# Per-half 32×32-block transposes through DRAM, now also used for the differential heads and the second layer's input, with the slot schedule retimed and a longer warm-up

A Trainium2 kernel in Tile, reviewed for correctness before it was run.

## The reference

~~~python
import math
import jax, jax.numpy as jnp
from jax import lax
import numpy as np
D_MODEL = 2048
BATCH = 1
SEQ = 256
DEPTH = 2
HEAD_DIM = 128
ROPE_THETA = 10000.0
NORM_EPS = 1e-6
A_HEADS = 8
A_WIDTH = A_HEADS * HEAD_DIM
DIL_CONFIGS = ((128, 1), (512, 4), (2048, 16))
B_HEADS = 4
B_VDIM = 2 * HEAD_DIM
B_WIDTH = B_HEADS * B_VDIM
Q_BLOCK = 128
C_HEADS = D_MODEL // HEAD_DIM
C_WIDTH = C_HEADS * HEAD_DIM
MOBA_BLOCK = 256
MOBA_TOPK = 3
MOBA_Q_CHUNK = 16
AB_IN = 3 * A_WIDTH + 3 * B_WIDTH + (A_WIDTH + B_WIDTH)
C_IN = 4 * C_WIDTH
N_AB = (DEPTH + 1) // 2
N_C = DEPTH // 2
kernel_name = "hybrid_dilated_diff_moba_gated"
def _rmsnorm(x, g):
    x32 = x.astype(jnp.float32)
    y = x32 * lax.rsqrt(jnp.mean(x32 * x32, axis=-1, keepdims=True) + NORM_EPS)
    return y * g.astype(jnp.float32)
def _rope(t, pos):
    dh = t.shape[-1]
    inv = 1.0 / (ROPE_THETA ** (jnp.arange(0, dh, 2, dtype=jnp.float32) / dh))
    ang = pos.astype(jnp.float32)[:, None] * inv[None, :]
    cos = jnp.concatenate([jnp.cos(ang), jnp.cos(ang)], axis=-1)
    sin = jnp.concatenate([jnp.sin(ang), jnp.sin(ang)], axis=-1)
    x1, x2 = jnp.split(t, 2, axis=-1)
    rot = jnp.concatenate([-x2, x1], axis=-1)
    return t * cos + rot * sin
def _heads(t, n_heads):
    b, s, w = t.shape
    return t.reshape(b, s, n_heads, w // n_heads).transpose(0, 2, 1, 3)
def _merge(t):
    b, h, s, d = t.shape
    return t.transpose(0, 2, 1, 3).reshape(b, s, h * d)
def _dilated_group(q, k, v, dil, nback):
    B, H, S, Dh = q.shape
    blk = nback
    L = -(-S // dil)
    L = -(-L // blk) * blk
    Sp = L * dil
    nb = L // blk
    pad = ((0, 0), (0, 0), (0, Sp - S), (0, 0))
    def split(t):
        t = jnp.pad(t, pad).reshape(B, H, L, dil, Dh).transpose(0, 1, 3, 2, 4)
        return t.reshape(B, H, dil, nb, blk, Dh)
    def with_prev(t):
        prev = jnp.pad(t[:, :, :, :-1], ((0, 0), (0, 0), (0, 0), (1, 0), (0, 0), (0, 0)))
        return jnp.concatenate([prev, t], axis=4)
    qs = split(q)
    kk = with_prev(split(k))
    vv = with_prev(split(v))
    s = jnp.einsum('bhrnid,bhrnjd->bhrnij', qs, kk) * (Dh ** -0.5)
    nbi = jnp.arange(nb)[:, None, None]
    i = jnp.arange(blk)[None, :, None]
    j = jnp.arange(2 * blk)[None, None, :]
    rel = blk + i - j
    kidx = (nbi - 1) * blk + j
    mask = (rel >= 0) & (rel <= nback) & (kidx >= 0)
    s = jnp.where(mask, s, -jnp.inf)
    m = jnp.max(s, axis=-1, keepdims=True)
    p = jnp.exp(s - m)
    den = jnp.sum(p, axis=-1, keepdims=True)
    o = jnp.einsum('bhrnij,bhrnjd->bhrnid', p, vv) / den
    lse = m + jnp.log(den)
    def unsplit(t):
        c = t.shape[-1]
        t = t.reshape(B, H, dil, L, c).transpose(0, 1, 3, 2, 4).reshape(B, H, Sp, c)
        return t[:, :, :S]
    return unsplit(o), unsplit(lse)
def _dilated_mixture(q, k, v):
    outs, lses = [], []
    for window, dil in DIL_CONFIGS:
        o, lse = _dilated_group(q, k, v, dil, window // dil)
        outs.append(o)
        lses.append(lse)
    w = jax.nn.softmax(jnp.stack(lses, axis=0), axis=0)
    return jnp.sum(w * jnp.stack(outs, axis=0), axis=0)
def _diff_attention(q1, q2, k1, k2, v, lam):
    B, H, S, Dh = q1.shape
    scale = Dh ** -0.5
    kpos = jnp.arange(S)
    def blk(c):
        start = c * Q_BLOCK
        qa = lax.dynamic_slice_in_dim(q1, start, Q_BLOCK, axis=2)
        qb = lax.dynamic_slice_in_dim(q2, start, Q_BLOCK, axis=2)
        qpos = start + jnp.arange(Q_BLOCK)
        mask = kpos[None, :] <= qpos[:, None]
        p1 = jax.nn.softmax(jnp.where(mask, jnp.einsum('bhid,bhjd->bhij', qa, k1) * scale, -jnp.inf), axis=-1)
        p2 = jax.nn.softmax(jnp.where(mask, jnp.einsum('bhid,bhjd->bhij', qb, k2) * scale, -jnp.inf), axis=-1)
        return jnp.einsum('bhij,bhjd->bhid', p1 - lam * p2, v)
    o = lax.map(blk, jnp.arange(S // Q_BLOCK))
    return o.transpose(1, 2, 0, 3, 4).reshape(B, H, S, v.shape[-1])
def _moba_attention(q, k, v):
    B, H, S, Dh = q.shape
    scale = Dh ** -0.5
    nb = -(-S // MOBA_BLOCK)
    Sp = nb * MOBA_BLOCK
    pad = ((0, 0), (0, 0), (0, Sp - S), (0, 0))
    q, k, v = jnp.pad(q, pad), jnp.pad(k, pad), jnp.pad(v, pad)
    kb = k.reshape(B, H, nb, MOBA_BLOCK, Dh)
    vb = v.reshape(B, H, nb, MOBA_BLOCK, Dh)
    n_sel = min(MOBA_TOPK, nb - 1)
    if n_sel > 0:
        kmean = jnp.mean(kb, axis=3)
        gate = jnp.einsum('bhsd,bhnd->bhsn', q, kmean)
        qblk = jnp.arange(Sp) // MOBA_BLOCK
        past = jnp.arange(nb)[None, :] < qblk[:, None]
        gate = jnp.where(past, gate, -jnp.inf)
        top_vals, top_idx = lax.top_k(gate, n_sel)
        top_valid = jnp.isfinite(top_vals)
    bi = jnp.arange(B)[:, None, None, None]
    hi = jnp.arange(H)[None, :, None, None]
    def step(c):
        start = c * MOBA_Q_CHUNK
        qc = lax.dynamic_slice_in_dim(q, start, MOBA_Q_CHUNK, axis=2)
        b_own = start // MOBA_BLOCK
        ko = lax.dynamic_index_in_dim(kb, b_own, axis=2, keepdims=False)
        vo = lax.dynamic_index_in_dim(vb, b_own, axis=2, keepdims=False)
        qpos = start + jnp.arange(MOBA_Q_CHUNK)
        kpos = b_own * MOBA_BLOCK + jnp.arange(MOBA_BLOCK)
        s_own = jnp.einsum('bhid,bhjd->bhij', qc, ko) * scale
        s_own = jnp.where(kpos[None, :] <= qpos[:, None], s_own, -jnp.inf)
        if n_sel == 0:
            p = jax.nn.softmax(s_own, axis=-1)
            return jnp.einsum('bhij,bhjd->bhid', p, vo)
        ic = lax.dynamic_slice_in_dim(top_idx, start, MOBA_Q_CHUNK, axis=2)
        vc = lax.dynamic_slice_in_dim(top_valid, start, MOBA_Q_CHUNK, axis=2)
        kg = kb[bi, hi, ic]
        vg = vb[bi, hi, ic]
        s_sel = jnp.einsum('bhid,bhikjd->bhikj', qc, kg) * scale
        s_sel = jnp.where(vc[..., None], s_sel, -jnp.inf)
        s_all = jnp.concatenate([s_own, s_sel.reshape(B, H, MOBA_Q_CHUNK, n_sel * MOBA_BLOCK)], axis=-1)
        p = jax.nn.softmax(s_all, axis=-1)
        p_own = p[..., :MOBA_BLOCK]
        p_sel = p[..., MOBA_BLOCK:].reshape(B, H, MOBA_Q_CHUNK, n_sel, MOBA_BLOCK)
        return jnp.einsum('bhij,bhjd->bhid', p_own, vo) + jnp.einsum('bhikj,bhikjd->bhid', p_sel, vg)
    o = lax.map(step, jnp.arange(Sp // MOBA_Q_CHUNK))
    o = o.transpose(1, 2, 0, 3, 4).reshape(B, H, Sp, Dh)
    return o[:, :, :S]
def _layer_ab(x, norm_g, w_in, w_out, lam_vec, subln_g, layer_idx, pos):
    h = jnp.matmul(_rmsnorm(x, norm_g).astype(x.dtype), w_in).astype(jnp.float32)
    cuts = np.cumsum([A_WIDTH, A_WIDTH, A_WIDTH, B_WIDTH, B_WIDTH, B_WIDTH]).tolist()
    aq, ak, av, bq, bk, bv, z = jnp.split(h, cuts, axis=-1)
    ya = _dilated_mixture(_rope(_heads(aq, A_HEADS), pos), _rope(_heads(ak, A_HEADS), pos), _heads(av, A_HEADS))
    ya = _merge(ya)
    Bn, S = x.shape[0], x.shape[1]
    bq = _rope(bq.reshape(Bn, S, B_HEADS, 2, HEAD_DIM).transpose(0, 2, 3, 1, 4), pos)
    bk = _rope(bk.reshape(Bn, S, B_HEADS, 2, HEAD_DIM).transpose(0, 2, 3, 1, 4), pos)
    bv = _heads(bv, B_HEADS)
    lam_vec = lam_vec.astype(jnp.float32)
    lam_init = 0.8 - 0.6 * math.exp(-0.3 * layer_idx)
    lam = jnp.exp(jnp.sum(lam_vec[0] * lam_vec[1])) - jnp.exp(jnp.sum(lam_vec[2] * lam_vec[3])) + lam_init
    yb = _diff_attention(bq[:, :, 0], bq[:, :, 1], bk[:, :, 0], bk[:, :, 1], bv, lam)
    yb = _rmsnorm(yb, subln_g) * (1.0 - lam_init)
    yb = _merge(yb)
    y = jnp.concatenate([ya, yb], axis=-1) * jax.nn.silu(z)
    return x + jnp.matmul(y.astype(x.dtype), w_out)
def _layer_c(x, norm_g, w_in, w_out, pos):
    h = jnp.matmul(_rmsnorm(x, norm_g).astype(x.dtype), w_in).astype(jnp.float32)
    cq, ck, cv, z = jnp.split(h, [C_WIDTH, 2 * C_WIDTH, 3 * C_WIDTH], axis=-1)
    yc = _moba_attention(_rope(_heads(cq, C_HEADS), pos), _rope(_heads(ck, C_HEADS), pos), _heads(cv, C_HEADS))
    y = _merge(yc) * jax.nn.silu(z)
    return x + jnp.matmul(y.astype(x.dtype), w_out)
def setup_inputs(seed: int = 0) -> dict:
    key = jax.random.key(seed)
    ks = jax.random.split(key, 10)
    f32 = jnp.float32
    x = jax.random.normal(ks[0], (BATCH, SEQ, D_MODEL), f32)
    norm_ab = 1.0 + 0.02 * jax.random.normal(ks[1], (N_AB, D_MODEL), f32)
    w_in_ab = jax.random.normal(ks[2], (N_AB, D_MODEL, AB_IN), f32) * D_MODEL ** -0.5
    w_out_ab = jax.random.normal(ks[3], (N_AB, A_WIDTH + B_WIDTH, D_MODEL), f32) * (A_WIDTH + B_WIDTH) ** -0.5
    lam_ab = 0.1 * jax.random.normal(ks[4], (N_AB, 4, HEAD_DIM), f32)
    subln_ab = 1.0 + 0.02 * jax.random.normal(ks[5], (N_AB, B_VDIM), f32)
    norm_c = 1.0 + 0.02 * jax.random.normal(ks[6], (N_C, D_MODEL), f32)
    w_in_c = jax.random.normal(ks[7], (N_C, D_MODEL, C_IN), f32) * D_MODEL ** -0.5
    w_out_c = jax.random.normal(ks[8], (N_C, C_WIDTH, D_MODEL), f32) * C_WIDTH ** -0.5
    final_norm = 1.0 + 0.02 * jax.random.normal(ks[9], (D_MODEL,), f32)
    return {"x": x, "norm_ab": norm_ab, "w_in_ab": w_in_ab, "w_out_ab": w_out_ab,
            "lam_ab": lam_ab, "subln_ab": subln_ab, "norm_c": norm_c, "w_in_c": w_in_c,
            "w_out_c": w_out_c, "final_norm": final_norm}
def reference(x, norm_ab, w_in_ab, w_out_ab, lam_ab, subln_ab, norm_c, w_in_c, w_out_c, final_norm):
    pos = jnp.arange(x.shape[1], dtype=jnp.int32)
    h = x
    for i in range(DEPTH):
        j = i // 2
        if i % 2 == 0:
            h = _layer_ab(h, norm_ab[j], w_in_ab[j], w_out_ab[j], lam_ab[j], subln_ab[j], i, pos)
        else:
            h = _layer_c(h, norm_c[j], w_in_c[j], w_out_c[j], pos)
    return _rmsnorm(h, final_norm).astype(x.dtype)
_drawn_inputs = setup_inputs
def setup_inputs(seed=0):
    import zlib
    import numpy as np
    out = dict(_drawn_inputs(seed))
    spreads = {}
    factors = {'norm_ab': 4.14, 'subln_ab': 8.0, 'norm_c': 8.0, 'final_norm': 2.788}
    for name, (base, spread) in spreads.items():
        noise = np.random.default_rng([zlib.crc32(name.encode()), seed]).standard_normal(out[name].shape)
        drawn = base * np.exp(spread * noise) if base else spread * noise
        out[name] = __import__('jax').numpy.asarray(drawn.astype(out[name].dtype))
    for name, factor in factors.items():
        out[name] = (out[name] * factor).astype(out[name].dtype)
    return out
~~~

## The kernel before

This version passed the check below.

~~~python
import math
from contextlib import ExitStack
import concourse.bass as bass
import concourse.tile as tile
from concourse import mybir
from concourse._compat import with_exitstack
F32 = mybir.dt.float32
F32R = mybir.dt.float32r
AF = mybir.ActivationFunctionType
ALU = mybir.AluOpType
AX = mybir.AxisListType
PSUM = bass.MemoryType.PSUM
P = 128
S = 256
D = 2048
KT = D // P
CW = 512
HD = 128
EPS = 1e-6
SCALE = HD ** -0.5
LAM_INIT = 0.8 - 0.6 * math.exp(-0.3 * 0)
AHEAD = 3
WARM = 10
RAW_BUFS = 3
SPLIT_BUFS = 4
ALIGN = 512
PAD = 384
def layer_chunks():
    c = []
    for g in range(4):
        c += [(kind, g) for kind in ("vqkz" if g == 0 else "qkzv")]
    return c + [("o", n) for n in range(4)]
def columns(layer, kind, g):
    if kind == "o":
        return g * CW
    if layer == 1:
        base = {"q": 0, "k": 4, "v": 8, "z": 12}[kind]
    elif g < 2:
        base = {"q": 0, "k": 2, "v": 4, "z": 12}[kind]
    else:
        base = {"q": 4, "k": 6, "v": 8, "z": 12}[kind]
    return (base + g) * CW
@with_exitstack
def trunk(ctx, tc, x_nat, x_t, w0, o0, w1, o1, g0, g1, gfin, lam, subln, cos_t, sin_t,
          mask_d, mask_c, ident_in, out):
    nc = tc.nc
    edge = ctx.enter_context(tc.tile_pool(name="edge", bufs=1))
    edge.tile([P, PAD // 4], F32, name="pad")
    const = ctx.enter_context(tc.tile_pool(name="const", bufs=1))
    wpool = ctx.enter_context(tc.tile_pool(name="wpool", bufs=SPLIT_BUFS))
    work = ctx.enter_context(tc.tile_pool(name="work", bufs=1))
    small = ctx.enter_context(tc.tile_pool(name="small", bufs=1))
    pacc = ctx.enter_context(tc.tile_pool(name="pacc", bufs=2, space=PSUM))
    patt = ctx.enter_context(tc.tile_pool(name="patt", bufs=1, space=PSUM))
    dram = ctx.enter_context(tc.tile_pool(name="dram", bufs=2, space=bass.MemoryType.DRAM))
    chunks = [(kind, layer, g) for layer in range(2) for kind, g in layer_chunks()]
    starts = range(0, KT * len(chunks), KT)
    total = KT * len(chunks)
    n_in = 16 * KT // 4
    n_layer = 20 * KT // 4
    NR = total // 4
    raws, splits = {}, {}
    def source(n):
        layer, i = divmod(n, n_layer)
        return (w0, w1)[layer][i] if i < n_in else (o0, o1)[layer][i - n_in]
    def load(n):
        if n >= NR or n in raws:
            return
        t = wpool.tile([P, 4 * CW], F32, tag="raw", name=f"raw{n}", bufs=RAW_BUFS)
        if n == 0:
            for i in range(3):
                if i != 1:
                    load_x(i)
                nc.sync.dma_start(t[:, (0, 1, 2)[i] * CW:(1, 2, 4)[i] * CW],
                                  source(0)[:, (0, 1, 2)[i] * CW:(1, 2, 4)[i] * CW])
        elif n < 4:
            for a in (0, 2):
                load_x(4 * n + a)
                nc.sync.dma_start(t[:, a * CW:(a + 2) * CW], source(n)[:, a * CW:(a + 2) * CW])
        else:
            nc.sync.dma_start(t, source(n))
        raws[n] = t
        for f in after_load.get(n, ()):
            f()
    def split(m):
        if m >= 2 * NR:
            return
        load(m // 2)
        r = raws[m // 2][:, 2 * (m % 2) * CW:2 * (m % 2 + 1) * CW]
        last = m - 2 * NR + 8
        if 0 <= last < 4:
            h = [xhl[2 * last + i].rearrange("p a b -> p (a b)") for i in range(2)]
            lo = [xhl[8 + 2 * last + i].rearrange("p a b -> p (a b)") for i in range(2)]
        else:
            ht = wpool.tile([P, 2 * CW], F32R, tag="wh", name=f"wh{m}")
            lt = wpool.tile([P, 2 * CW], F32R, tag="wl", name=f"wl{m}")
            h, lo = ([t[:, i:i + CW] for i in range(0, 2 * CW, CW)] for t in (ht, lt))
        if m < 2 or 0 <= last < 4:
            for i in range(2):
                if m == 0:
                    split_x(0, i, xr(i))
                rr = r[:, i * CW:(i + 1) * CW]
                nc.scalar.activation(h[i], rr, AF.Copy)
                nc.vector.tensor_sub(lo[i], rr, h[i].bitcast(F32))
        else:
            nc.scalar.activation(ht, r, AF.Copy)
            nc.vector.tensor_sub(lt, r, ht.bitcast(F32))
        splits[m] = (h, lo)
    g_sb = small.tile([P, 2, KT], F32, name="g_sb")
    ones = const.tile([P, P], F32, name="ones")
    half = small.tile([P, 1], F32, name="half")
    nc.vector.memset(ones, 1.0)
    nc.vector.memset(half, -0.5)
    warm = small.tile([P, 1], F32, tag="warm", name="warm")
    nc.scalar.activation(warm, half, AF.Tanh)
    xraw = [work.tile([P, 4, S], F32, tag=f"yt{i}", name=f"xraw{i}") for i in range(KT // 4)]
    pw = patt.tile([P, P], F32, tag="O", name="pw")
    for i in range(WARM):
        nc.tensor.matmul(pw, ones, ones, start=True, stop=True)
    def load_x(kt):
        nc.sync.dma_start(xraw[kt // 4][:, kt % 4:kt % 4 + 2], x_t[:, kt:kt + 2])
        if kt == 0:
            nc.sync.dma_start(g_sb[:, 0], g0)
    def xr(kt):
        return xraw[kt // 4][:, kt % 4]
    xhl = [const.tile([P, 2, S], F32R, name=f"x{i}") for i in range(KT)]
    x_ins = []
    def split_x(layer, kt, src):
        g = g_sb[:, layer, kt:kt + 1]
        h, lo = xhl[kt][:, 0], xhl[kt][:, 1]
        x_ins.append(nc.scalar.activation(h, src, AF.Copy, scale=g).ins)
        nc.vector.scalar_tensor_tensor(lo, src, g, h.bitcast(F32), op0=ALU.mult, op1=ALU.subtract)
    x_sb = const.tile([P, 2, D], F32, name="x_sb")
    cosN = const.tile([P, 2, HD], F32, name="cosN")
    sinN = const.tile([P, 2, HD], F32, name="sinN")
    md = const.tile([P, 3 * P], F32, name="md")
    mc = const.tile([P, 3 * P], F32, name="mc")
    ident = const.tile([P, P], F32, name="ident")
    sub_bc = const.tile([P, S], F32, name="sub_bc")
    lam_bc = work.tile([P, 4, HD], F32, tag="yb", name="lam_bc")
    def ld(dst, src):
        return lambda: nc.sync.dma_start(dst, src)
    after_load = {
        6: [ld(cosN, cos_t), ld(sinN, sin_t), ld(ident, ident_in)],
        9: [ld(md, mask_d), ld(lam_bc.rearrange("p a b -> p (a b)"), lam.to_broadcast([P, 4 * HD]))],
        20: [ld(mc, mask_c), ld(sub_bc, subln.to_broadcast([P, S]))],
        24: [ld(g_sb[:, 1], g1), ld(x_sb, x_nat)],
    }
    for m in range(AHEAD):
        split(m)
        if m:
            split_x(0, 2 * m, xr(2 * m))
            split_x(0, 2 * m + 1, xr(2 * m + 1))
    nlam = small.tile([P, 1], F32, name="nlam")
    rn = small.tile([P, 2], F32, name="rn")
    ssq = small.tile([P, 2, 4], F32, name="ssq")
    def rsqrt_mean(dst, sums, n):
        v = small.tile([P, 2], F32, tag="v2", name="v2", bufs=2)
        nc.vector.tensor_scalar(v, sums, 1.0 / n, EPS, op0=ALU.mult, op1=ALU.add)
        nc.gpsimd.tensor_tensor(dst, v, half.to_broadcast([P, 2]), op=ALU.pow)
    def first_r_a():
        with tc.issue_after(x_ins[-1]):
            for t in xraw:
                nc.scalar.activation(t, t, AF.Square)
        for i in (0, 2):
            nc.vector.tensor_add(xraw[i], xraw[i], xraw[i + 1])
        nc.vector.tensor_add(xraw[0], xraw[0], xraw[2])
        nc.vector.tensor_add(xraw[0][:, 0:2], xraw[0][:, 0:2], xraw[0][:, 2:4])
        nc.vector.tensor_add(xraw[0][:, 0], xraw[0][:, 0], xraw[0][:, 1])
    def first_r_b():
        pr = patt.tile([P, 2], F32, tag="O", name="pr0")
        for tt in range(2):
            nc.tensor.matmul(pr[:, tt:tt + 1], xraw[0][:, 0, tt * P:(tt + 1) * P], ones[:, 0:1],
                             start=True, stop=True)
        rsqrt_mean(rn, pr, D)
    def next_sums():
        s = small.tile([P, 2], F32, tag="s2", name="s2")
        nc.vector.tensor_reduce(s, ssq, axis=AX.X, op=ALU.add)
        rsqrt_mean(rn, s, D)
    def lam_calc():
        pd = work.tile([P, HD], F32, tag="t1", name="lamp")
        sm = small.tile([P, 2], F32, tag="lams", name="lams")
        for i in range(2):
            nc.vector.tensor_tensor_reduce(out=pd, in0=lam_bc[:, 2 * i], in1=lam_bc[:, 2 * i + 1],
                                           scale=1.0, scalar=0.0, op0=ALU.mult, op1=ALU.add,
                                           accum_out=sm[:, i:i + 1])
        e = small.tile([P, 2], F32, tag="lame", name="lame")
        nc.scalar.activation(e, sm, AF.Exp)
        nc.vector.tensor_sub(nlam, e[:, 1:2], e[:, 0:1])
        nc.vector.tensor_scalar(nlam, nlam, -LAM_INIT, None, op0=ALU.add)
    fill = {}
    def at(slot, f, *a):
        fill.setdefault(slot, []).append((f, a))
    yh, yl = [], []
    U, Q, K, V = {}, {}, {}, {}
    def turn(src, bt, tt):
        nc.vector.transpose(bt[:, :, tt].rearrange("p c h j -> p h c j"),
                            src.rearrange("p (h c j) -> p h c j", h=4, c=4))
    def place(bt, name):
        t = work.tile([P, 2, 4, 4, 32], F32, tag=name, name=name)
        d = dram.tile([P, 4, S], F32, tag="dt", name="dt")
        nc.gpsimd.dma_start(d, bt.rearrange("p c t h j -> p c (t h j)"))
        dv = d.rearrange("(a i) c (t x) -> c t i a x", a=4, t=2)
        for tt in range(2):
            for c in range(4):
                nc.gpsimd.dma_start(t[32 * c:32 * c + 32, tt].rearrange("p a h j -> p a (h j)"), dv[c, tt])
        return t
    def evac_z(ps, layer, g, tt, box):
        if tt == 0:
            box["bt"] = work.tile([P, 4, 2, 4, 32], F32, tag="bz", name="bz")
        z = work.tile([P, CW], F32, tag="t1", name="zt")
        th = work.tile([P, CW], F32, tag="t2", name="zth")
        nc.scalar.activation(z, ps[:, tt], AF.Copy, scale=rn[:, tt:tt + 1])
        nc.scalar.activation(th, z, AF.Tanh, scale=0.5)
        nc.vector.scalar_tensor_tensor(z, th, 1.0, z, op0=ALU.add, op1=ALU.mult)
        turn(z, box["bt"], tt)
        if tt == 1:
            U[layer, g] = place(box["bt"], "u")
    def evac_rope(ps, name, store, layer, g, tt, box):
        if tt == 0:
            box["bt"] = work.tile([P, 4, 2, 4, 32], F32, tag="bz", name="bz")
        t1 = work.tile([P, CW], F32, tag="t1", name="rt1")
        t2 = work.tile([P, CW], F32, tag="t2", name="rt2")
        r, n = rn[:, tt:tt + 1], HD // 2
        p4, a4, b4 = (x.rearrange("p (h d) -> p h d", h=4) for x in (ps[:, tt], t1, t2))
        co, si = (x[:, tt, None, :].to_broadcast([P, 4, HD]) for x in (cosN, sinN))
        nc.vector.scalar_tensor_tensor(a4, p4, r, co, op0=ALU.mult, op1=ALU.mult)
        nc.vector.scalar_tensor_tensor(b4[:, :, 0:n], p4[:, :, n:HD], r, si[:, :, 0:n], op0=ALU.mult, op1=ALU.mult)
        nc.vector.scalar_tensor_tensor(b4[:, :, n:HD], p4[:, :, 0:n], r, si[:, :, n:HD], op0=ALU.mult, op1=ALU.mult)
        nc.vector.tensor_add(t1, t1, t2)
        turn(t1, box["bt"], tt)
        if tt == 1:
            box["t"] = place(box["bt"], name)
    def split_rope(name, store, layer, g, box):
        t, tts = box["t"], (1,) if name == "q" else (0, 1)
        hi, lo = (work.tile([P, 4, P * len(tts)], F32R, tag=name + i, name=name + i) for i in "hl")
        for i, tt in enumerate(tts):
            a, b = (x[:, :, i * P:(i + 1) * P].rearrange("p h (a j) -> p h a j", a=4) for x in (hi, lo))
            v = t[:, tt].rearrange("p a h j -> p h a j")
            nc.scalar.activation(a, v, AF.Copy)
            nc.vector.tensor_sub(b, v, a.bitcast(F32))
        first = None
        if name == "q":
            first = t[:, 1].rearrange("p a h j -> p (a h j)")
            nc.scalar.activation(first.rearrange("p (h a j) -> p h a j", h=4, a=4),
                                 t[:, 0].rearrange("p a h j -> p h a j"), AF.Copy)
        store[layer, g] = (t if first is None else first, hi, lo)
    def evac_v(ps, layer, g):
        both = layer == 0 and g >= 2
        v = work.tile([P, CW], F32, tag="v", name="v") if not both else None
        vh = work.tile([P, 2, CW], F32R, tag="vh", name="vh")
        vl = work.tile([P, 2, CW], F32R, tag="vl", name="vl")
        for tt in range(2):
            rs = rn[:, tt:tt + 1]
            if tt == 0 or both:
                nc.scalar.activation(vh[:, tt], ps[:, tt], AF.Copy, scale=rs)
                nc.vector.scalar_tensor_tensor(vl[:, tt], ps[:, tt], rs, vh[:, tt].bitcast(F32),
                                               op0=ALU.mult, op1=ALU.subtract)
            else:
                nc.scalar.activation(v, ps[:, tt], AF.Copy, scale=rs)
        V[layer, g] = (v, vh, vl)
    def mm3(out_, lh, ll, rh, rl, start=True, stop=True):
        for i, (l, r) in enumerate(((lh, rh), (lh, rl), (ll, rh))):
            nc.tensor.matmul(out_, l, r, start=start and i == 0, stop=stop and i == 2)
    def softmax(layer, g, h, mask):
        (q, qh, ql), (k, kh, kl) = Q[layer, g], K[layer, g]
        ps = patt.tile([P, 3 * P], F32, tag="S", name="ps_s", bufs=2)
        nc.tensor.matmul(ps[:, 0:P], q[:, h * P:(h + 1) * P], k[:, 0, :, h], start=True, stop=True)
        mm3(ps[:, P:3 * P], qh[:, h], ql[:, h], kh[:, h], kl[:, h])
        st = small.tile([P, 3, 2], F32, tag="st", name="st", bufs=4)
        p = work.tile([P, 3 * P], F32, tag="p", name="p", bufs=5)
        for i, sl in enumerate((slice(0, P), slice(P, 3 * P))):
            nc.vector.tensor_tensor_reduce(out=p[:, sl], in0=ps[:, sl], in1=mask[:, sl], scale=-SCALE,
                                           scalar=3.0e38, op0=ALU.add, op1=ALU.min,
                                           accum_out=st[:, 0, i:i + 1])
        for i, sl in enumerate((slice(0, P), slice(P, 3 * P))):
            nc.scalar.activation(p[:, sl], p[:, sl], AF.Exp, bias=st[:, 0, i:i + 1], scale=-1.0,
                                 accum_out=st[:, 1, i:i + 1])
        nc.vector.reciprocal(st[:, 2], st[:, 1])
        return p, st
    def attn_s(layer, g, h, mask, box):
        p, st = softmax(layer, g, h, mask)
        for i, sl in enumerate((slice(0, P), slice(P, 3 * P))):
            nc.vector.tensor_scalar(p[:, sl], p[:, sl], st[:, 2, i:i + 1], None, op0=ALU.mult)
        box["p"] = p
    def diff_s(layer, g, h, box, which):
        box[which] = softmax(layer, g, 2 * h + which, mc)
        if which == 1:
            (p, st), (p2, st2) = box[0], box[1]
            c = small.tile([P, 2], F32, tag="c2", name="c2", bufs=2)
            nc.vector.tensor_scalar(c, st2[:, 2], nlam, None, op0=ALU.mult)
            for i, sl in enumerate((slice(0, P), slice(P, 3 * P))):
                nc.vector.tensor_scalar(p2[:, sl], p2[:, sl], c[:, i:i + 1], None, op0=ALU.mult)
                nc.vector.scalar_tensor_tensor(p[:, sl], p[:, sl], st[:, 2, i:i + 1], p2[:, sl],
                                               op0=ALU.mult, op1=ALU.add)
            box["p"] = p
    def attn_t(box):
        p = box["p"]
        bt = work.tile([P, 4, 3, 32], F32, tag="bt", name="bt", bufs=2)
        nc.vector.transpose(bt.rearrange("p c b j -> p b c j"), p.rearrange("p (b c j) -> p b c j", b=3, c=4))
        d = dram.tile([P, 4, 3 * 32], F32, tag="d", name="d")
        nc.gpsimd.dma_start(d, bt.rearrange("p c b j -> p c (b j)"))
        pt = p.rearrange("p (a x) -> p a x", a=4)
        dv = d.rearrange("(a i) c x -> c i a x", a=4)
        for c in range(4):
            nc.gpsimd.dma_start(pt[32 * c:32 * c + 32], dv[c])
    def attn_h(box, both=False):
        n = 3 if both else 2
        pt = box["p"].rearrange("p (a b j) -> p b a j", a=4, b=3)
        th = work.tile([P, n * P], F32R, tag="th", name="th", bufs=2)
        tl = work.tile([P, n * P], F32R, tag="tl", name="tl", bufs=2)
        th4, tl4 = (t.rearrange("p (b a j) -> p b a j", b=n, a=4) for t in (th, tl))
        nc.scalar.activation(th4, pt[:, 0:n], AF.Copy)
        nc.vector.tensor_sub(tl4, pt[:, 0:n], th4.bitcast(F32))
        t = None
        if not both:
            t = work.tile([P, P], F32, tag="t", name="t", bufs=2)
            nc.scalar.activation(t.rearrange("p (a j) -> p a j", a=4), pt[:, 2], AF.Copy)
        box["t"] = (t, th, tl)
    def y_tiles():
        for i in range(4):
            a = work.tile([P, 4, S], F32R, tag=f"yt{i}", name=f"yh{i}")
            b = const.tile([P, 4, S], F32R, name=f"yl{i}")
            for lst, t in ((yh, a), (yl, b)):
                lst += [t[:, j] for j in range(4)]
    def finish_y(kt, src, u, f):
        y = work.tile([P, S], F32, tag="y", name="y", bufs=2)
        y4, s4 = (x.rearrange("p (t a j) -> p t a j", t=2, a=4) for x in (y, src))
        nc.vector.scalar_tensor_tensor(y4, s4, f, u, op0=ALU.mult, op1=ALU.mult)
        nc.scalar.activation(yh[kt], y, AF.Copy)
        nc.vector.tensor_sub(yl[kt], y, yh[kt].bitcast(F32))
    def attn_o(layer, g, h, box):
        (v, vh, vl), (t, th, tl) = V[layer, g], box["t"]
        po = patt.tile([P, S], F32, tag="O", name="po")
        vs = slice(h * HD, (h + 1) * HD)
        mm3(po, vh[:, 0, vs], vl[:, 0, vs], th, tl, stop=False)
        nc.tensor.matmul(po[:, P:S], v[:, vs], t, start=False, stop=True)
        finish_y(4 * g + h, po, U[layer, g][:, :, :, h], 0.5)
    def diff_o(layer, g, h, box):
        (_, vh, vl), (_, th, tl) = V[layer, g], box["t"]
        po = patt.tile([P, 2, S], F32, tag="O", name="pdo")
        vs = slice(h * S, (h + 1) * S)
        for i, (tt, kb) in enumerate(((0, 0), (1, 0), (1, 1))):
            ts = slice(i * P, (i + 1) * P)
            mm3(po[:, tt], th[:, ts], tl[:, ts], vh[:, kb, vs], vl[:, kb, vs], start=kb == 0, stop=kb == tt)
        sq = small.tile([P, 2], F32, tag="sq", name="sq", bufs=2)
        yb = work.tile([P, 2, S], F32, tag="yb", name="yb")
        for tt in range(2):
            nc.scalar.activation(yb[:, tt], po[:, tt], AF.Square, accum_out=sq[:, tt:tt + 1])
        rb = small.tile([P, 2], F32, tag="rb", name="rb", bufs=2)
        rsqrt_mean(rb, sq, S)
        for tt in range(2):
            nc.vector.scalar_tensor_tensor(yb[:, tt], po[:, tt], rb[:, tt:tt + 1], sub_bc,
                                           op0=ALU.mult, op1=ALU.mult)
        box["yb"] = yb
    def diff_y(layer, g, h, box):
        yb = box["yb"]
        pt = patt.tile([P, 2, S], F32, tag="T", name="ps_yt")
        for tt in range(2):
            for d in range(2):
                nc.tensor.transpose(pt[:, d, tt * P:(tt + 1) * P], yb[:, tt, d * P:(d + 1) * P], ident)
        for d in range(2):
            finish_y(4 * g + 2 * h + d, pt[:, d], U[layer, g][:, :, :, 2 * h + d],
                     0.5 * (1.0 - LAM_INIT))
    def evac_o(ps, layer, n):
        for tt in range(2):
            x = x_sb[:, tt, n * CW:(n + 1) * CW]
            nc.vector.tensor_add(x, ps[:, tt], x)
            j = work.tile([P, CW], F32, tag="t1", name="junk_o")
            nc.scalar.activation(j, x, AF.Square, accum_out=ssq[:, tt, n:n + 1])
    def next_x(n, half_):
        pt = patt.tile([P, 2, S], F32, tag="T", name="ps_xt")
        for i in range(2):
            kt = 4 * n + 2 * half_ + i
            for tt in range(2):
                nc.tensor.transpose(pt[:, i, tt * P:(tt + 1) * P], x_sb[:, tt, kt * P:(kt + 1) * P], ident)
        for i in range(2):
            split_x(1, 4 * n + 2 * half_ + i, pt[:, i])
    gf = []
    def load_gf():
        for i in range(2):
            t = work.tile([P, 2 * CW], F32, tag="qk"[i], name=f"gf{i}")
            nc.scalar.dma_start(t, gfin[:, i * 2 * CW:(i + 1) * 2 * CW].to_broadcast([P, 2 * CW]))
            gf.append(t)
    def times_g(n):
        for tt in range(2):
            x = x_sb[:, tt, n * CW:(n + 1) * CW]
            nc.vector.tensor_mul(x, x, gf[n // 2][:, (n % 2) * CW:(n % 2 + 1) * CW])
    def last_chunk():
        base = 2 * NR - 8
        part = small.tile([P, 2], F32, tag="part", name="part")
        fs = small.tile([P, 2, 4], F32, tag="fs", name="fs")
        c0 = 3 * CW
        for tt, widths in ((0, (CW,)), (1, (CW // 2, CW // 2))):
            nc.vector.memset(fs[:, tt], 0.0)
            at_col = 0
            for i, w in enumerate(widths):
                ps = pacc.tile([P, w], F32, tag="acc", name=f"last{tt}_{i}")
                for kt in range(KT):
                    if tt == 0 and kt % 2 == 0:
                        split(base + kt // 2 + AHEAD)
                    wh, wl = splits[base + kt // 2]
                    cs = slice(at_col, at_col + w)
                    a_h, a_l = yh[kt][:, tt * P:(tt + 1) * P], yl[kt][:, tt * P:(tt + 1) * P]
                    b_h, b_l = wh[kt % 2][:, cs], wl[kt % 2][:, cs]
                    for j, (l, r) in enumerate(((a_h, b_h), (a_h, b_l), (a_l, b_h))):
                        nc.tensor.matmul(ps, l, r, start=kt == 0 and j == 0, stop=kt == KT - 1 and j == 2)
                    if tt == 0:
                        for f, a in fill.pop(4 * NR - KT + kt, []):
                            f(*a)
                if i == 0:
                    s = small.tile([P, 1], F32, tag="s1", name="s1", bufs=2)
                    nc.vector.tensor_reduce(s, ssq[:, tt, 0:3], axis=AX.X, op=ALU.add)
                    nc.vector.tensor_scalar(part[:, tt:tt + 1], s, 1.0 / D, EPS, op0=ALU.mult, op1=ALU.add)
                x = x_sb[:, tt, c0 + at_col:c0 + at_col + w]
                nc.vector.tensor_add(x, ps, x)
                j = work.tile([P, w], F32, tag="t1", name="junk_l")
                nc.scalar.activation(j, x, AF.Square, accum_out=fs[:, tt, i:i + 1])
                if i + 1 < len(widths):
                    nc.vector.tensor_scalar(part[:, tt:tt + 1], fs[:, tt, i:i + 1], 1.0 / D, part[:, tt:tt + 1],
                                            op0=ALU.mult, op1=ALU.add)
                else:
                    nc.vector.tensor_scalar(fs[:, tt, 2:3], fs[:, tt, i:i + 1], 1.0 / D, part[:, tt:tt + 1],
                                            op0=ALU.mult, op1=ALU.add)
                    nc.gpsimd.tensor_tensor(fs[:, tt, 3:4], fs[:, tt, 2:3], half, op=ALU.pow)
                nc.vector.tensor_mul(x, x, gf[1][:, CW + at_col:CW + at_col + w])
                at_col += w
            for n in range(4):
                x = x_sb[:, tt, n * CW:(n + 1) * CW]
                if n % 2 == 0:
                    nc.vector.tensor_scalar(x, x, fs[:, tt, 3:4], None, op0=ALU.mult)
                else:
                    nc.scalar.activation(x, x, AF.Copy, scale=fs[:, tt, 3:4])
                nc.sync.dma_start(out[tt * P:(tt + 1) * P, n * CW:(n + 1) * CW], x)
    at(14, first_r_a)
    at(19, first_r_b)
    at(40, y_tiles)
    at(44, lam_calc)
    L1 = 4 * n_layer
    at(L1 + 16 * KT + 12, load_gf)
    at(L1 + 3, next_sums)
    for (kind, layer, g), slot0 in list(zip(chunks, starts))[:-1]:
        ps = pacc.tile([P, 2, CW], F32, tag="acc", name=f"acc{slot0}")
        nxt = slot0 + KT
        for slot in range(slot0, nxt):
            if slot % 2 == 0:
                split(slot // 2 + AHEAD)
                load((slot // 2 + AHEAD) // 2 + 1)
            if layer == 0 and slot < KT and 2 * AHEAD <= slot + 4 < KT:
                split_x(0, slot + 4, xr(slot + 4))
            wh, wl = (x[slot % 2] for x in splits[slot // 2])
            kt = slot - slot0
            for b in range(2):
                bs = slice(b * P, (b + 1) * P)
                a_h, a_l = (yh[kt][:, bs], yl[kt][:, bs]) if kind == "o" else \
                    (xhl[kt][:, 0, bs], xhl[kt][:, 1, bs])
                mm3(ps[:, b], a_h, a_l, wh, wl, start=kt == 0, stop=kt == KT - 1)
            for f, a in fill.pop(slot, []):
                f(*a)
        if kind in "zqk":
            box = {}
            for tt in range(2):
                if kind == "z":
                    at(nxt + 2 * tt, evac_z, ps, layer, g, tt, box)
                else:
                    at(nxt + 2 * tt, evac_rope, ps, kind, (Q, K)[kind == "k"], layer, g, tt, box)
            if kind != "z":
                at(nxt + 13, split_rope, kind, (Q, K)[kind == "k"], layer, g, box)
            if kind != "k":
                continue
            if layer == 0 and g >= 2:
                for h in range(2):
                    box = {}
                    at(nxt + 14 + 6 * h, diff_s, layer, g, h, box, 0)
                    at(nxt + 16 + 6 * h, diff_s, layer, g, h, box, 1)
                    at(nxt + 18 + 6 * h, attn_t, box)
                    at(nxt + 32 + 5 * h, attn_h, box, True)
                    at(nxt + 34 + 5 * h, diff_o, layer, g, h, box)
                    at(nxt + 38 + 5 * h, diff_y, layer, g, h, box)
            else:
                for h in range(4):
                    box = {}
                    at(nxt + 14 + 3 * h, attn_s, layer, g, h, md if layer == 0 else mc, box)
                    at(nxt + 17 + 3 * h, attn_t, box)
                    at(nxt + 32 + 2 * h, attn_h, box)
                    at(nxt + 34 + 2 * h, attn_o, layer, g, h, box)
        elif kind == "v":
            if slot0 == 0:
                at(nxt + 5, evac_v, ps, layer, g)
            else:
                evac_v(ps, layer, g)
        else:
            evac_o(ps, layer, g)
            if layer == 0:
                at(nxt + 3, next_x, g, 0)
                at(nxt + 6, next_x, g, 1)
            else:
                at(nxt + 4, times_g, g)
    last_chunk()
def _tables(np):
    inv = (np.float32(1.0) / (np.float32(10000.0) ** (np.arange(0, HD, 2, dtype=np.float32) / np.float32(HD)))
           ).astype(np.float32)
    ang = (np.arange(S, dtype=np.float32)[:, None] * inv[None, :]).astype(np.float32)
    cos, sin = np.cos(ang).astype(np.float32), np.sin(ang).astype(np.float32)
    cos_t, sin_t = (np.concatenate([a, b], 1).reshape(2, P, HD).transpose(1, 0, 2)
                    for a, b in ((cos, cos), (-sin, sin)))
    i, j = np.arange(S)[:, None], np.arange(S)[None, :]
    rel = i - j
    ok = rel >= 0
    count = sum((ok & (rel % d == 0) & (rel <= w)).astype(np.float64)
                for w, d in ((128, 1), (512, 4), (2048, 16)))
    dil = np.where(count > 0, np.log(np.maximum(count, 1.0)) / SCALE, -1.0e30).astype(np.float32)
    cau = np.where(ok, 0.0, -1.0e30).astype(np.float32)
    def blocks(m):
        return np.ascontiguousarray(np.concatenate([m[:P, :P], m[P:, :]], 1))
    return (np.ascontiguousarray(cos_t), np.ascontiguousarray(sin_t), blocks(dil), blocks(cau),
            np.eye(P, dtype=np.float32))
def kernel(x, norm_ab, w_in_ab, w_out_ab, lam_ab, subln_ab, norm_c, w_in_c, w_out_c, final_norm):
    import numpy as np
    import concourse.bacc as bacc
    from concourse.bass_utils import run_bass_kernel_spmd
    def weights(w, layer, kinds):
        w = np.asarray(w)[0]
        parts = []
        for kind, g in layer_chunks():
            if kind in kinds:
                c0 = columns(layer, kind, g)
                parts.append(w[:, c0:c0 + CW].reshape(4, 4, P, CW).transpose(0, 2, 1, 3).reshape(4, P, 4 * CW))
        return np.ascontiguousarray(np.concatenate(parts))
    xx = np.asarray(x)[0]
    cos_t, sin_t, dil, cau, eye = _tables(np)
    ins = {
        "x_nat": np.ascontiguousarray(xx.reshape(2, P, D).transpose(1, 0, 2)),
        "x_t": np.ascontiguousarray(xx.T.reshape(KT, P, S).transpose(1, 0, 2)),
        "w0": weights(w_in_ab, 0, "qkzv"), "o0": weights(w_out_ab, 0, "o"),
        "w1": weights(w_in_c, 1, "qkzv"), "o1": weights(w_out_c, 1, "o"),
        "g0": np.ascontiguousarray(np.asarray(norm_ab)[0].reshape(KT, P).T),
        "g1": np.ascontiguousarray(np.asarray(norm_c)[0].reshape(KT, P).T),
        "gfin": np.ascontiguousarray(np.asarray(final_norm).reshape(1, D)),
        "lam": np.ascontiguousarray(np.asarray(lam_ab)[0].reshape(1, 4 * HD)),
        "subln": np.ascontiguousarray(np.asarray(subln_ab)[0].reshape(1, S)),
        "cos_t": cos_t, "sin_t": sin_t, "mask_d": dil, "mask_c": cau, "ident_in": eye,
    }
    nc = bacc.Bacc("TRN2", target_bir_lowering=False, num_devices=1)
    arrays, args = {}, []
    for name, a in ins.items():
        arrays[f"in_{name}"] = a
        args.append(nc.dram_tensor(f"in_{name}", a.shape, mybir.dt.from_np(a.dtype), kind="ExternalInput").ap())
    args.append(nc.dram_tensor("out_0", (S, D), F32, kind="ExternalOutput").ap())
    with tile.TileContext(nc) as tc:
        trunk(tc, *args)
    r = run_bass_kernel_spmd(nc, [arrays], core_ids=[0])
    return r.results[0]["out_0"].reshape(1, S, D)
~~~

## The change

The old `turn`/`place` pair becomes one `turn` that transposes each 128-token half on the Vector engine, stores it to DRAM at once, and gathers both halves after the second. The same path replaces TensorE transposes for `yb` of group 2 and for the first three column blocks of the layer-1 input, freeing TensorE time. Evacuations move to consecutive slots, and the attention work moves later so that the DRAM round trips have time to land. Group 3 keeps a tighter timetable because the output projection needs its rows at once, and the warm-up grows to 13 matmuls.

~~~diff
--- before.py
+++ after.py
@@ -19,9 +19,9 @@
 EPS = 1e-6
 SCALE = HD ** -0.5
 LAM_INIT = 0.8 - 0.6 * math.exp(-0.3 * 0)
 AHEAD = 3
-WARM = 10
+WARM = 13
 RAW_BUFS = 3
 SPLIT_BUFS = 4
 ALIGN = 512
 PAD = 384
@@ -124,11 +124,12 @@
     def xr(kt):
         return xraw[kt // 4][:, kt % 4]
     xhl = [const.tile([P, 2, S], F32R, name=f"x{i}") for i in range(KT)]
     x_ins = []
-    def split_x(layer, kt, src):
+    def split_x(layer, kt, src, dst=None):
         g = g_sb[:, layer, kt:kt + 1]
-        h, lo = xhl[kt][:, 0], xhl[kt][:, 1]
+        dst = xhl[kt] if dst is None else dst
+        h, lo = dst[:, 0], dst[:, 1]
         x_ins.append(nc.scalar.activation(h, src, AF.Copy, scale=g).ins)
         nc.vector.scalar_tensor_tensor(lo, src, g, h.bitcast(F32), op0=ALU.mult, op1=ALU.subtract)
     x_sb = const.tile([P, 2, D], F32, name="x_sb")
     cosN = const.tile([P, 2, HD], F32, name="cosN")
@@ -192,34 +193,31 @@
     def at(slot, f, *a):
         fill.setdefault(slot, []).append((f, a))
     yh, yl = [], []
     U, Q, K, V = {}, {}, {}, {}
-    def turn(src, bt, tt):
-        nc.vector.transpose(bt[:, :, tt].rearrange("p c h j -> p h c j"),
-                            src.rearrange("p (h c j) -> p h c j", h=4, c=4))
-    def place(bt, name):
-        t = work.tile([P, 2, 4, 4, 32], F32, tag=name, name=name)
-        d = dram.tile([P, 4, S], F32, tag="dt", name="dt")
-        nc.gpsimd.dma_start(d, bt.rearrange("p c t h j -> p c (t h j)"))
-        dv = d.rearrange("(a i) c (t x) -> c t i a x", a=4, t=2)
-        for tt in range(2):
-            for c in range(4):
-                nc.gpsimd.dma_start(t[32 * c:32 * c + 32, tt].rearrange("p a h j -> p a (h j)"), dv[c, tt])
-        return t
+    def turn(src, box, tt, name, into=None):
+        n = src.shape[1]
+        bt = work.tile([P, n], F32, tag="bz", name="bz", bufs=2).rearrange("p (c h j) -> p c h j", c=4, j=32)
+        nc.vector.transpose(bt.rearrange("p c h j -> p h c j"), src.rearrange("p (h c j) -> p h c j", c=4, j=32))
+        d = dram.tile([P, 4, n // 4], F32, tag="dt", name="dt", bufs=4)
+        nc.gpsimd.dma_start(d, bt.rearrange("p c h j -> p c (h j)"))
+        box[tt] = d.rearrange("(a i) c x -> c i a x", a=4)
+        if tt == 1:
+            t = work.tile([P, 2, CW], F32, tag=name, name=name) if into is None else into
+            box["t"] = t = t.rearrange("p t (a h j) -> p t a h j", a=4, j=32)
+            for i in range(2):
+                for c in range(4):
+                    nc.gpsimd.dma_start(t[32 * c:32 * c + 32, i].rearrange("p a h j -> p a (h j)"), box[i][c])
     def evac_z(ps, layer, g, tt, box):
-        if tt == 0:
-            box["bt"] = work.tile([P, 4, 2, 4, 32], F32, tag="bz", name="bz")
         z = work.tile([P, CW], F32, tag="t1", name="zt")
         th = work.tile([P, CW], F32, tag="t2", name="zth")
         nc.scalar.activation(z, ps[:, tt], AF.Copy, scale=rn[:, tt:tt + 1])
         nc.scalar.activation(th, z, AF.Tanh, scale=0.5)
         nc.vector.scalar_tensor_tensor(z, th, 1.0, z, op0=ALU.add, op1=ALU.mult)
-        turn(z, box["bt"], tt)
+        turn(z, box, tt, "u")
         if tt == 1:
-            U[layer, g] = place(box["bt"], "u")
+            U[layer, g] = box["t"]
     def evac_rope(ps, name, store, layer, g, tt, box):
-        if tt == 0:
-            box["bt"] = work.tile([P, 4, 2, 4, 32], F32, tag="bz", name="bz")
         t1 = work.tile([P, CW], F32, tag="t1", name="rt1")
         t2 = work.tile([P, CW], F32, tag="t2", name="rt2")
         r, n = rn[:, tt:tt + 1], HD // 2
         p4, a4, b4 = (x.rearrange("p (h d) -> p h d", h=4) for x in (ps[:, tt], t1, t2))
@@ -227,11 +225,9 @@
         nc.vector.scalar_tensor_tensor(a4, p4, r, co, op0=ALU.mult, op1=ALU.mult)
         nc.vector.scalar_tensor_tensor(b4[:, :, 0:n], p4[:, :, n:HD], r, si[:, :, 0:n], op0=ALU.mult, op1=ALU.mult)
         nc.vector.scalar_tensor_tensor(b4[:, :, n:HD], p4[:, :, 0:n], r, si[:, :, n:HD], op0=ALU.mult, op1=ALU.mult)
         nc.vector.tensor_add(t1, t1, t2)
-        turn(t1, box["bt"], tt)
-        if tt == 1:
-            box["t"] = place(box["bt"], name)
+        turn(t1, box, tt, name)
     def split_rope(name, store, layer, g, box):
         t, tts = box["t"], (1,) if name == "q" else (0, 1)
         hi, lo = (work.tile([P, 4, P * len(tts)], F32R, tag=name + i, name=name + i) for i in "hl")
         for i, tt in enumerate(tts):
@@ -324,19 +320,18 @@
             for lst, t in ((yh, a), (yl, b)):
                 lst += [t[:, j] for j in range(4)]
     def finish_y(kt, src, u, f):
         y = work.tile([P, S], F32, tag="y", name="y", bufs=2)
-        y4, s4 = (x.rearrange("p (t a j) -> p t a j", t=2, a=4) for x in (y, src))
-        nc.vector.scalar_tensor_tensor(y4, s4, f, u, op0=ALU.mult, op1=ALU.mult)
+        nc.vector.scalar_tensor_tensor(y.rearrange("p (t a j) -> p t a j", t=2, a=4), src, f, u, op0=ALU.mult, op1=ALU.mult)
         nc.scalar.activation(yh[kt], y, AF.Copy)
         nc.vector.tensor_sub(yl[kt], y, yh[kt].bitcast(F32))
     def attn_o(layer, g, h, box):
         (v, vh, vl), (t, th, tl) = V[layer, g], box["t"]
         po = patt.tile([P, S], F32, tag="O", name="po")
         vs = slice(h * HD, (h + 1) * HD)
         mm3(po, vh[:, 0, vs], vl[:, 0, vs], th, tl, stop=False)
         nc.tensor.matmul(po[:, P:S], v[:, vs], t, start=False, stop=True)
-        finish_y(4 * g + h, po, U[layer, g][:, :, :, h], 0.5)
+        finish_y(4 * g + h, po.rearrange("p (t a j) -> p t a j", t=2, a=4), U[layer, g][:, :, :, h], 0.5)
     def diff_o(layer, g, h, box):
         (_, vh, vl), (_, th, tl) = V[layer, g], box["t"]
         po = patt.tile([P, 2, S], F32, tag="O", name="pdo")
         vs = slice(h * S, (h + 1) * S)
@@ -352,23 +347,31 @@
         for tt in range(2):
             nc.vector.scalar_tensor_tensor(yb[:, tt], po[:, tt], rb[:, tt:tt + 1], sub_bc,
                                            op0=ALU.mult, op1=ALU.mult)
         box["yb"] = yb
+        if g < 3:
+            for tt in range(2):
+                turn(yb[:, tt], box, tt, None, yb)
     def diff_y(layer, g, h, box):
-        yb = box["yb"]
-        pt = patt.tile([P, 2, S], F32, tag="T", name="ps_yt")
-        for tt in range(2):
-            for d in range(2):
-                nc.tensor.transpose(pt[:, d, tt * P:(tt + 1) * P], yb[:, tt, d * P:(d + 1) * P], ident)
+        if g == 3:
+            pt = patt.tile([P, 2, S], F32, tag="T", name="ps_yt")
+            for tt in range(2):
+                for d in range(2):
+                    nc.tensor.transpose(pt[:, d, tt * P:(tt + 1) * P], box["yb"][:, tt, d * P:(d + 1) * P], ident)
         for d in range(2):
-            finish_y(4 * g + 2 * h + d, pt[:, d], U[layer, g][:, :, :, 2 * h + d],
-                     0.5 * (1.0 - LAM_INIT))
+            src = pt[:, d].rearrange("p (t a j) -> p t a j", t=2, a=4) if g == 3 else box["t"][:, :, :, d]
+            finish_y(4 * g + 2 * h + d, src, U[layer, g][:, :, :, 2 * h + d], 0.5 * (1.0 - LAM_INIT))
     def evac_o(ps, layer, n):
         for tt in range(2):
             x = x_sb[:, tt, n * CW:(n + 1) * CW]
             nc.vector.tensor_add(x, ps[:, tt], x)
             j = work.tile([P, CW], F32, tag="t1", name="junk_o")
             nc.scalar.activation(j, x, AF.Square, accum_out=ssq[:, tt, n:n + 1])
+    def turn_x(n, box, tt):
+        turn(x_sb[:, tt, n * CW:(n + 1) * CW], box, tt, "qk"[n % 2])
+    def turned_x(n, h, box):
+        kt = 4 * n + h
+        split_x(1, kt, box["t"][:, :, :, h], xhl[kt].rearrange("p b (t a j) -> p b t a j", t=2, a=4))
     def next_x(n, half_):
         pt = patt.tile([P, 2, S], F32, tag="T", name="ps_xt")
         for i in range(2):
             kt = 4 * n + 2 * half_ + i
@@ -460,39 +463,48 @@
         if kind in "zqk":
             box = {}
             for tt in range(2):
                 if kind == "z":
-                    at(nxt + 2 * tt, evac_z, ps, layer, g, tt, box)
+                    at(nxt + tt, evac_z, ps, layer, g, tt, box)
                 else:
-                    at(nxt + 2 * tt, evac_rope, ps, kind, (Q, K)[kind == "k"], layer, g, tt, box)
+                    at(nxt + tt, evac_rope, ps, kind, (Q, K)[kind == "k"], layer, g, tt, box)
             if kind != "z":
-                at(nxt + 13, split_rope, kind, (Q, K)[kind == "k"], layer, g, box)
+                at(nxt + 18, split_rope, kind, (Q, K)[kind == "k"], layer, g, box)
             if kind != "k":
                 continue
+            late = g == 3
+            first = nxt + (20 if late else 22)
             if layer == 0 and g >= 2:
                 for h in range(2):
                     box = {}
-                    at(nxt + 14 + 6 * h, diff_s, layer, g, h, box, 0)
-                    at(nxt + 16 + 6 * h, diff_s, layer, g, h, box, 1)
-                    at(nxt + 18 + 6 * h, attn_t, box)
-                    at(nxt + 32 + 5 * h, attn_h, box, True)
-                    at(nxt + 34 + 5 * h, diff_o, layer, g, h, box)
-                    at(nxt + 38 + 5 * h, diff_y, layer, g, h, box)
+                    at(first + 5 * h, diff_s, layer, g, h, box, 0)
+                    at(first + 2 + 5 * h, diff_s, layer, g, h, box, 1)
+                    at(first + 4 + 5 * h, attn_t, box)
+                    at(first + 15 + 5 * h, attn_h, box, True)
+                    wait = 0 if late else 9 * h
+                    at(first + 16 + 5 * h + wait, diff_o, layer, g, h, box)
+                    at(first + (20 + 4 * h if late else 29 + 14 * h), diff_y, layer, g, h, box)
             else:
                 for h in range(4):
                     box = {}
-                    at(nxt + 14 + 3 * h, attn_s, layer, g, h, md if layer == 0 else mc, box)
-                    at(nxt + 17 + 3 * h, attn_t, box)
-                    at(nxt + 32 + 2 * h, attn_h, box)
-                    at(nxt + 34 + 2 * h, attn_o, layer, g, h, box)
+                    at(first + 3 * h, attn_s, layer, g, h, md if layer == 0 else mc, box)
+                    at(first + 3 + 3 * h, attn_t, box)
+                    at(first + (13 if late else 15) + 3 * h, attn_h, box)
+                    at(first + (15 if late else 17) + 3 * h, attn_o, layer, g, h, box)
         elif kind == "v":
             if slot0 == 0:
                 at(nxt + 5, evac_v, ps, layer, g)
             else:
                 evac_v(ps, layer, g)
         else:
             evac_o(ps, layer, g)
-            if layer == 0:
+            if layer == 0 and g < 3:
+                box = {}
+                for tt in range(2):
+                    at(nxt + 1 + tt, turn_x, g, box, tt)
+                for h in range(4):
+                    at(nxt + 18 + h, turned_x, g, h, box)
+            elif layer == 0:
                 at(nxt + 3, next_x, g, 0)
                 at(nxt + 6, next_x, g, 1)
             else:
                 at(nxt + 4, times_g, g)
~~~

## The check

The check is the build for the chip, then a run in the instruction-level simulator with its race detector on. The run must end, and the outputs must be finite and agree with the reference within bounds. The ways it can end:

A. it passes
B. a data race: two accesses to the same memory (SBUF, PSUM or DRAM) that nothing orders, a PSUM bank conflict among them
C. a semaphore race: a wait that different increments can meet, or an increment or clear that is not ordered with a wait and can change what the wait sees
D. deadlock or hang: instructions wait on each other for ever, whether the build finds the cycle, the simulator stops, or the run times out
E. NaN or inf turns up in an output or on the way
F. wrong values: finite, but they differ from the reference by more than the check allows
G. a read of memory that was never written or still holds another tile's data, or an access out of bounds
H. the build refuses the kernel: no space, an operand or instruction that the hardware rules do not allow, or a check of the builder such as low-precision accumulation
I. the chip stops the program with an error

## The review, before the run

**Layout of `turn`.** The block transpose gives `bt[32a+i,c,h,j] = src[32a+j, 128h+32c+i]`. The gather from `"(a i) c x -> c i a x"` writes `t[32c+i, tt, a, h, j]`, so partition f holds feature 128h+f of token 32a+j. That is the old `place` layout, so `U[...][:, :, :, h]`, `k[:, 0, :, h]` and `split_rope` index it correctly. With n=256, h has extent 2 and is the `d` of `diff_y`. The loops over `i` and `c` cover all 128 partitions and both halves, so nothing stays unwritten.

**In-place `yb`.** `turn(yb[:, tt], box, tt, None, yb)` transposes both halves before any gather writes `yb`. Tile orders each gather after the transpose that read its half of `yb` and after the DMA that filled its DRAM tile. `box[0]`, `box[1]` and `box["t"]` are overwritten only after `diff_s` has finished and after `th, tl` have been unpacked. Group 3 never calls `turn` here, and `diff_y` then uses `box["yb"]`.

**Single-slot tags, in code order (layer 0).**
- `yb`: group 2 has `first`=182, writes at 198 and 212, last reads at 211 and 225. Group 3 has `first`=244, writes at 260 and 265, reads at 264 and 268. Each write follows the previous tile's last read.
- `q`: gathers at 33, 81, 145, 209, then `turn_x` at 274 and 306, then layer 1 from 353. Last readers are 79, 127, 189, 251, 293 and 325. The tightest gap is 79 to 81, and it holds (399 to 401 in layer 1).
- `k`: gathers at 49, 97, 161, 225, 290, 369. Last readers are 79, 127, 189, 251, 309.
- `u`: gathers at 65, 113, 177, 241. Last readers are 96, 144, 225, 268.
- `v/vh/vl`: `evac_v` at the ends of chunks (128, 192, 256). Last readers before each are 96, 144, 212.
- `p` (five slots): at most four alive. `th/tl/t` (two slots): at most two alive.

No reader of an old tile depends on the new one, so no slot cycle was found.

**Rotating tags.** `bz` holds two 2 KiB halves in place of one 4 KiB tile, so SBUF use does not grow. In `dt`, each pair is written and gathered without another pair between its halves. The smaller `[P,4,64]` tile shares the tag of the larger one.

**Producers before consumers.**
- `split_rope` for k at `nxt + 18` precedes `first` at `nxt + 20` or `nxt + 22`.
- Layer 0 `o0` reads `yh[12]` at slot 268 and `yh[14]` at 270. `diff_y` writes 12 and 13 at 264, and 14 and 15 at 268.
- Layer 1 `o0` reads `yh[12..15]` at 588..591. `attn_o` writes them at 579, 582, 585 and 588.
- Layer 1 reads `xhl[kt]` at 320+kt. `turned_x` writes 0–3 at 290–293, 4–7 at 306–309 and 8–11 at 322–325. `next_x` writes 12–15 at 323 and 326. Layer 0's last `xhl` read is slot 255.
- Every `at` targets a slot not yet passed, and the `times_g` call at 628 is still popped by `last_chunk`.

**PSUM.** Tags and sizes are unchanged at eight banks: four for `acc`, two for `S`, one each for `O` and `T`. `pw` still uses `start=True, stop=True`, so 13 warm-ups leave no accumulation behind.

**Operands.** `split_x` writes `dst[:, 0]` as `[P,2,4,32]`, matching `box["t"][:, :, :, h]`. `finish_y` gets three views of that shape. All Vector inputs start at partition 0. The gathers are `[32,4,128]` or `[32,4,64]` on both sides.

**Numerics.** The moved transposes only carry data; the hi/lo split arithmetic is unchanged.

**Semaphores.** The kernel writes none by hand, so Tile generates every wait.

**Least trust.** The in-place gather into `yb`, together with the mixed-size `dt` tiles, since these are the new memory patterns. Both are ordered by tile accesses.

Chances: A 91%, B 2%, C 1%, D 2%, E 0.5%, F 1.5%, G 1%, H 1%, I 0%.
Forecast: A

## The result

The version passed the check. It also gave the right result on a Trainium2 chip.

## Why

**The new layout is the old one.** `turn` writes `t[32c+i, tt, a, h, j]` for token 32a+j of half `tt` and feature 128h+32c+i, as `place` did. `split_rope`, `attn_s` and `U[layer, g][:, :, :, h]` could therefore stay as they were. The new readers follow the same order: `xhl[kt].rearrange("p b (t a j) -> p b t a j", t=2, a=4)` puts the token axis in (t, a, j). Swapping `a` and `j` after the arrow in one of these views alone would have changed its shape from 4 by 32 to 32 by 4. Swapping them inside the parentheses, as in `(t j a)`, would have kept the shape and permuted the tokens of the view (not run).

**The in-place `yb`.** `nc.vector.transpose(...)` reads `yb[:, tt]` into a separate `bz` tile. That tile goes to `d`, and the gathers back into `into` stand after both transposes. Each step shares a tile with the next, so Tile orders them. `box` is also reused: `turn` overwrites `box[0]`, `box[1]` and `box["t"]`. This is safe because `diff_o` unpacks `box["t"]` on its first line and the softmax pairs were used up in `diff_s`.

**The single `yb` slot.** Group 2 has `first` = 182. `diff_o` runs at 198 and 212, and `diff_y` at 211 and 225, so each write follows the last read of the tile before it. `wait = 0 if late else 9 * h` secures this. Without the 9, the second `diff_o` would stand at 203. The first write of the new tile would then precede, in code, the `diff_y` at 211 that still reads the old tile. Whether the scheduler would lift that reader ahead or the build would find a deadlock is not shown (not run).

**Group 3's deadline.** `late` moves `first` to `nxt + 20` and shortens some later offsets.
- In layer 0, `diff_y` at 264 and 268 fills `yh[12]` to `yh[15]`, and the first output chunk reads them from slot 268, with `yh[14]` at 270. On group 2's timetable they would be filled at 275 and 289, after those reads.
- In layer 1, `attn_o` stands at 579, 582, 585 and 588, each ahead of the read of its own tile at 588 to 591. On the ordinary timetable the last would stand at 592. `y_tiles` runs only once, so slot 591 would read layer 0's `yh[15]`: finite and wrong (not run).

**Layer 1's input.** `turned_x` writes the first twelve `xhl` tiles at 290–293, 306–309 and 322–325. `next_x` writes the last four at 323 and 326. The matmuls read tile kt at 320+kt. The last block keeps the TensorE path. Through `turned_x` it would have been written at 338 to 341, after its reads at 332 to 335.

**Borrowed slots.** `turn_x` uses tags `q` and `k` between the layers: `q` at 274 and 306, `k` at 290. The last attention readers stand at 251, and layer 1's own tiles come at 353 and 369.

**Rotating tiles.** Two `dt` tiles must be alive at once, because both halves are gathered after the second store. `bz` takes two 2 KiB halves in place of one 4 KiB tile, so space does not grow.

The evidence is one pass and one correct chip run. No variant with a part left out is shown, so each slip above is reasoned from code order. How much slack the DRAM round trips have, and whether the change is faster, is not settled.

## On a chip

On a chip each store into `d` must have landed before the gathers that read it start. The Trainium skill's "DMA: Bandwidth & Descriptors" says that sharing a queue does not order such a pair and that the completion semaphore does; here those waits come from Tile. The chip run gave the right result, which supports the waits but shows neither timing nor margin.

## The review in hindsight

The forecast was right. What decided it was placing the writes of the single-slot tags it listed against their last readers, and the producers with close deadlines against their consumers, in actual slot numbers. The line "group 2 has `first`=182, writes at 198 and 212, last reads at 211 and 225" closes one of the two closest `yb` reuses, where one slot separates reader and next writer; the other is 264 to 265 in group 3, in the same entry. The `yh[12]` and `xhl` counts close the deadlines that the retiming put at risk.

One real gap is coverage of layer 1. The review lists `yb`, `q`, `k`, `u` and the `v` tags for layer 0, but for layer 1 only the first `q` and `k` gathers, one `q` gap and the `yh` and `xhl` deadlines. It leaves out the single-slot `qh`, `ql`, `kh` and `kl` in both layers; `split_rope` writes them at `nxt + 18`, after the last `attn_s` or `diff_s` of the group before. The `u` and `v` tags there were not listed. They do hold. The `u` gathers at 433, 497 and 561 follow last readers at 416, 464 and 528, and `evac_v` at the ends of chunks (448, 512, 576) follows the same readers.

## What to carry to other kernels

When a change moves work along a hand-made timetable, write down for each single-slot tag the position of every first write and of the last read of the tile before it, and for each consumer the position of its producer. Count every group and both layers, because a special case such as `late` may be the only thing that meets a deadline. When a helper gains an in-place or borrowed-slot use, check that the old contents are fully read in code order before the first write back, and that keys shared in a state dictionary are used up first.
